# A change to a kernel

A Trainium2 kernel in Tile. Each change is traced through the code before it is run; then its result is given, and at the end why.

## The inputs

From the reference program:

~~~python
D_MODEL = 1024
BATCH = 1
SEQ = 256
DEPTH = 2
HEAD_DIM = 64
A_HEADS = 4
IDX_HEADS = 8
IDX_DIM = 64
DSA_TOPK_MAX = 256
DSA_IDX_SCALE = (IDX_HEADS ** -0.5) * (IDX_DIM ** -0.5)
B_HEADS = 4
MOBA_BLOCK = 256
MOBA_TOPK = 3
MOBA_Q_CHUNK = 64
C_HEADS = 8
Q_BLOCK = 128
D_FF = 2816
ROPE_THETA = 10000.0
RMS_EPS = 1e-6
A_WIDTH = A_HEADS * HEAD_DIM
B_WIDTH = B_HEADS * HEAD_DIM
C_WIDTH = C_HEADS * HEAD_DIM
MIX_WIDTH = A_WIDTH + B_WIDTH + C_WIDTH
IN_SIZES = (A_WIDTH, HEAD_DIM, HEAD_DIM, IDX_HEADS * IDX_DIM, IDX_DIM, IDX_HEADS,
            B_WIDTH, B_WIDTH, B_WIDTH,
            C_WIDTH, C_WIDTH, C_WIDTH, C_HEADS, C_WIDTH)
IN_WIDTH = sum(IN_SIZES)
CTX_LEN = 256
GRID_W = 64
N_EVEN = (DEPTH + 1) // 2
N_ODD = DEPTH // 2
EPS = 1e-6
ML_HEADS = 4
ML_DQK = 128
ML_DV = 128
ML_CHUNK = 64
ML_QK_W = ML_HEADS * ML_DQK
ML_W = ML_HEADS * ML_DV
ML_GATES = 4 * ML_HEADS
GLA_HEADS = 4
GLA_DK = 64
GLA_DV = 128
GLA_LR = 16
GLA_TAU = 16.0
GLA_CHUNK = 32
RW_HEAD = 64
def setup_inputs(seed=0):
    out = dict(first_inputs(seed))
    for name, value in second_inputs(seed + 1).items():
        if name != "x":
            out[name + "_2"] = value
    return out
def setup_inputs(seed=0):
    import zlib
    import numpy as np
    out = dict(_drawn_inputs(seed))
    spreads = {}
    factors = {'a_q_norm': 5.354,
     'a_k_norm': 4.771,
     'b_q_norm': 5.813,
     'b_k_norm': 6.247,
     'c_q_norm': 5.351,
     'c_k_norm': 4.983,
     'norm_g_2': 3.111,
     'ffn_conv_b_2': 8.0,
     'ev_conv_b_2': 200.0,
     'ev_gla_b_2': 5.902,
     'ev_head_g_2': 113.06,
     'rw_w1_2': 176.774,
     'rw_w2_2': 172.854,
     'rw_a0_2': 5.859,
     'rw_a1_2': 5.848,
     'rw_a2_2': 5.867,
     'rw_w0_2': 3.816}
    for name, (base, spread) in spreads.items():
        noise = np.random.default_rng([zlib.crc32(name.encode()), seed]).standard_normal(out[name].shape)
        drawn = base * np.exp(spread * noise) if base else spread * noise
        out[name] = jnp.asarray(drawn.astype(out[name].dtype))
    for name, factor in factors.items():
        out[name] = (out[name] * factor).astype(out[name].dtype)
    return out
~~~

## The kernel

This version passes the check below. Parts that the changes do not touch are left out, as marked.

~~~python
from contextlib import ExitStack, contextmanager, nullcontext
import numpy as np
import concourse.bass as bass
import concourse.tile as tile
from concourse import mybir
from concourse.masks import make_identity
F32 = mybir.dt.float32
F32R = mybir.dt.float32r
BF16 = mybir.dt.bfloat16
I32 = mybir.dt.int32
AF = mybir.ActivationFunctionType
ALU = mybir.AluOpType
AX = mybir.AxisListType
P = 128
D = 1024
NKC = 8
DFF = 2816
S = 256
EPS = 1e-6
# ... lines 20 to 74 left out
class Core:
    def __init__(self, ctx, tc, tables, vecs, vmap):
        self.tc = tc
        self.nc = tc.nc
        self.ctx = ctx
        self.cp = ctx.enter_context(self.pool("const", 1))
        self.xp = ctx.enter_context(self.pool("resid", 1))
        self.n = 0
        self.share = False
        self.ones = self.cp.tile([P, 1], F32, name="ones")
        self.nc.vector.memset(self.ones, 1.0)
        self.neghalf = self.cp.tile([P, 4], F32, name="neghalf")
        self.nc.vector.memset(self.neghalf, -0.5)
        self.rs = ctx.enter_context(self.pool("rsqrt", 2))
        self.ident = self.cp.tile([P, P], F32, name="ident")
        make_identity(self.nc, self.ident)
        self.tables, self.consts = tables, {}
        self.load_consts(self.cp, "all")
        self.vecs = self.cp.tile([P, vecs.shape[1]], F32, name="vecs")
        self.nc.sync.dma_start(self.vecs, vecs)
        self.vmap = vmap
# ... lines 96 to 106 stand in the diff
        t = pool.tile([P, CONST_W[group]], F32, name=f"consts_{group}")
        self.nc.sync.dma_start(t, self.tables[group])
# ... lines 109 to 114 left out
    def vec(self, name):
        a, n = self.vmap[name]
        return self.vecs[:, a:a + n]
    def early(self, mark):
        return self.tc.high_priority(max(0, self.tc.cur_priority - mark)) if mark is not None else nullcontext()
    def nm(self, s):
        self.n += 1
# ... lines 122 to 129 stand in the diff
        return self.psc.tile([P, 512], F32, tag="sc", name=self.nm("psc"))
    def ptr(self):
# ... lines 132 to 135 left out
    def psum(self, mm, sm, score=0, turn=0, out=0):
        with ExitStack() as st:
            self.pm, self.ps, self.psc, self.pst, self.pso = (
                st.enter_context(self.pool(self.nm("psum"), n, space=bass.MemoryType.PSUM)) if n else None
                for n in (mm, sm, score, turn, out))
            yield
    def fill(self, room):
        t, n = self.ident.bitcast(BF16), room.shape[1]
        for c in range(0, n, 2 * P):
            w = min(n - c, 2 * P)
            self.nc.tensor.matmul(room[:, c:c + w], t[:, :P], t[:, :w], start=True, stop=True)
    def psm(self):
        return self.ps.tile([P, 512], F32, tag="sm", name=self.nm("psm"))
    def rsqrt(self, x):
        v, n = self.nc.vector, int(np.prod(x.shape[1:]))
        y, u = (self.rs.tile([P, 64], F32, tag=t, name=self.nm(t))[:x.shape[0], :n] for t in ("rsy", "rsu"))
        if len(x.shape) == 3:
            y, u = (t.rearrange("p (a b) -> p a b", a=x.shape[1]) for t in (y, u))
        v.tensor_scalar(y.bitcast(I32), x.bitcast(I32), 1, None, op0=ALU.logical_shift_right)
        v.tensor_scalar(y.bitcast(I32), y.bitcast(I32), -1, 0x5f3759df, op0=ALU.mult, op1=ALU.add)
        for step in range(3):
            v.tensor_tensor(u, y, y, op=ALU.mult)
# ... lines 158 to 164 stand in the diff
        raw = raw.rearrange("p (k c) -> p k c", k=nk)
        self.last_load = self.nc.sync.dma_start(raw, ap.rearrange("(k p) c -> p k c", p=P))
        if rows:
            parts = [raw[:, k:k + nk // 2] for k in range(0, nk, nk // 2)]
        else:
            parts = [raw[:, :, c:min(c + P, ncol)] for c in range(0, ncol, P)]
        out = []
        for i, part in enumerate(parts):
            k, c = part.shape[1:]
            hi, lo = (self.wp.tile([P, 1024], F32R, tag=t, name=self.nm(t), bufs=self.wbufs[1])[:, :k * c]
                      .rearrange("p (k c) -> p k c", k=k) for t in ("hi", "lo"))
            self.split(hi, lo, part, self.nc.gpsimd if self.share and i else None)
            out.append((hi, lo))
        return out
    def mm3(self, out, wh, wl, xh, xl, start, stop):
        mm = self.nc.tensor.matmul
        mm(out, wh, xh, start=start, stop=False)
        mm(out, wh, xl, start=False, stop=False)
        mm(out, wl, xh, start=False, stop=stop)
    def dense_t(self, out, w, xs, k0=0, last=True):
        wh, wl = w
        nk = wh.shape[1]
        for i in range(nk):
            x = xs[k0 + i]
            self.mm3(out, wh[:, i], wl[:, i], x[0], x[1], k0 + i == 0, last and i == nk - 1)
    def dense_pair(self, w, m, xs, n):
        ps = [self.pmm()[:, :n] for _ in range(2)]
        k, nk = 0, len(xs)
# ... lines 193 to 198 left out
    def dense_tok(self, outs, pieces, xs, n):
        mm = self.nc.tensor.matmul
        for i, out in enumerate(outs):
            a = slice(i * P, (i + 1) * P)
            k, nk = 0, len(xs)
# ... lines 204 to 210 left out
    def pre(self, norm, x, src, g):
        nc = self.nc
        norm.add(src)
        nc.scalar.activation(x[0], src, AF.Copy, scale=g)
        nc.vector.scalar_tensor_tensor(x[1], src, g, _f(x[0]), op0=ALU.mult, op1=ALU.subtract)
    def token_sums(self, accs):
        ps, nt = self.psm(), accs[0].shape[1] // P
        for j, acc in enumerate(accs):
            for i in range(nt):
                self.nc.tensor.matmul(ps[:, j * nt + i:j * nt + i + 1], acc[:, i * P:(i + 1) * P], self.ones, start=True, stop=True)
        return ps[:, :nt * len(accs)]
# ... lines 222 to 247 stand in the diff
                self.pre(norm, xs[m], h[:, m], g[:, m:m + 1])
            else:
                norm.add(h[:, m])
        return (xs, norm.rstd()) if g is not None else None
class Norm:
    def __init__(self, C, N, pool=None):
        self.C, self.N, self.pool = C, N, pool or C.tp
        self.acc = None
    def add(self, src, eng=None):
        C, nc, N = self.C, self.C.nc, self.N
# ... lines 258 to 261 left out
        sq = C.tp.tile([P, C.width], F32, tag="sq", name=C.nm("sq"), bufs=C.squares)[:, :N]
        nc.scalar.activation(sq, src, AF.Square)
        (eng or nc.vector).tensor_tensor(self.acc, self.acc, sq, op=ALU.add)
    def columns(self):
        return self.C.rms(self.C.token_sums([self.acc]), self.C.tp)
    def rstd(self):
        col = self.columns()
        row = self.C.tp.tile([P, self.C.width], F32, tag="rrow", name=self.C.nm("rrow"), bufs=1)[:, :self.N]
        self.C.nc.vector.tensor_copy(row, self.C.spread(col))
        return col, row
class Update:
    def __init__(self, C, X, mv, n, seqs, last=False, room=None):
        self.C, self.X, self.gate, self.seqs, self.last = C, X, mv.t[n], seqs, last
        self.N, self.room = S * len(seqs), room
        self.accs, self.y = [], []
    def sum(self, j, eng, fill):
        C = self.C
        if j == len(self.accs):
            if self.room is None:
                acc = C.tp.tile([P, C.width], F32, tag=f"sum{j}", name=C.nm("sum"), bufs=1)[:, :self.N]
            else:
                acc = self.room[:, j * self.N:(j + 1) * self.N]
            self.accs.append(acc)
            return fill(self.accs[j])
        t = C.tp.tile([P, C.width], F32, tag="sq", name=C.nm("sq"), bufs=C.squares)[:, :self.N]
# ... lines 287 to 325 stand in the diff
    with C.pool(C.nm("ffn"), 1) as xp:
        return _first_ffn(C, h, wg, wu, wd, xs, rstd, gnext, norm, xp)
def _first_ffn(C, h, wg, wu, wd, xs, rstd, gnext, norm, xp):
    nc, N = C.nc, S
    ah = xp.tile([P, 22, N], F32R, tag="ah", name=C.nm("ah"))
    al = xp.tile([P, 22, N], F32R, tag="al", name=C.nm("al"))
# ... lines 332 to 338 stand in the diff
            nc.scalar.activation(t, t, AF.Silu)
            nc.gpsimd.tensor_tensor(t, t, rstd, op=ALU.mult)
            gate.append(t)
        for j, p in enumerate(C.dense_pair(wu, 2 * b, xs, N)):
            a = C.tp.tile([P, N], F32, tag="t1", name=C.nm("a"))
            nc.vector.tensor_tensor(a, p, gate[j], op=ALU.mult)
            C.split(ah[:, 2 * b + j], al[:, 2 * b + j], a)
# ... lines 346 to 349 left out
def _first_mixer(C, h, w_in, w_misc, w_out, l, xin, gnext, xp, tp):
    nc = C.nc
    xs, (rcol, rrow) = xin
    N = S
    NT = N // P
    C.share = True
    cos, sin, mask = C.cst("cos"), C.cst("sin"), C.cst("mask")
    headsel = C.cst("headsel")
    vec = lambda n: C.vec(f"{n}{l}")
# ... lines 359 to 382 left out
    def ssq(z, p):
        sq = tp.tile([P, N], F32, tag="zsq", name=C.nm("zsq"))
# ... lines 385 to 399 left out
        t = tp.tile([P, P], F32, tag="pg", name=C.nm("pg"), bufs=1)
# ... lines 401 to 416 left out
    def shared_keys(z):
# ... lines 418 to 430 left out
        def spread():
            for half, dst in ((0, T.ki), (64, T.ka)):
                pd = C.psm()
                nc.tensor.matmul(pd[:, :N], C.cst("dup")[half:half + 64], kk[half:half + 64], start=True, stop=True)
                for e in range(2):
                    nc.scalar.activation(dst[64 * e:64 * e + 64, e], pd[64 * e:64 * e + 64, :N], AF.Copy)
# ... lines 437 to 452 left out
        nc.scalar.activation(e, e, AF.Exp, scale=-1.0)
        nc.scalar.activation(e, e, AF.Ln, bias=1.0)
        nc.vector.scalar_tensor_tensor(x, x, 0.0, e, op0=ALU.min, op1=ALU.subtract)
        nc.vector.tensor_tensor_scan(cum, C.onesw(N)[fr], x, 0.0, op0=ALU.mult, op1=ALU.add)
# ... lines 457 to 471 left out
        pg = perm_gain(gain) if roped else None
# ... lines 473 to 510 left out
    def attend(nh, score, bias, vfun, c0, gate):
# ... lines 512 to 521 left out
                t = ts[hh] = tp.tile([P, NK], F32, tag="st", name=C.nm("st"), bufs=3)
# ... lines 523 to 544 left out
        for i in range(NT):
# ... lines 546 to 553 left out
            src = pt[:, :wide].rearrange("p (m t) -> p m t", t=P)[:, :nh // 2]
            if gate is not None:
                g = o_sb.rearrange("p (m t) -> p m t", t=P)
                nc.vector.scalar_tensor_tensor(g, gate[:, :, tok], 1.0, src, op0=ALU.add, op1=ALU.mult)
                src = g
# ... lines 559 to 564 left out
    def scaled(qr, term):
        def bias(t, p, i, hh):
# ... lines 567 to 591 left out
        t = tp.tile([P, NK], F32, tag="st", name=C.nm("st"), bufs=3)
# ... lines 593 to 624 left out
    C.share = False
    return out
class HeadTiles:
    def __init__(self, C, pool):
        nc = C.nc
        self.qc, self.kc, self.kb, self.ka, self.ki = (
            pool.tile([P, n, S], F32, name=name) for name, n in (("qc", 8), ("kc", 8), ("kb", 4), ("ka", 2), ("ki", 2)))
        for t in (self.qc, self.kc, self.kb, self.ka, self.ki):
            nc.gpsimd.memset(t, 0.0)
        for hh in range(8):
            r = slice(64 - 64 * (hh % 2), 72 - 64 * (hh % 2))
            nc.gpsimd.tensor_copy(self.qc[r, hh], C.cst("onehot")[r, hh:hh + 1].to_broadcast([8, S]))
def log_sigmoid(C, out, x, t):
    nc = C.nc
    nc.scalar.activation(t, x, AF.Abs)
    nc.scalar.activation(t, t, AF.Exp, scale=-1.0)
# ... lines 641 to 657 stand in the diff
                c0 = i * D + k * P
# ... lines 659 to 665 stand in the diff
class ModVecs:
    def __init__(self, C, mods):
        nc, parts, l = C.nc, mods.out, mods.l
        self.shift = {0: parts[0], 2: parts[3]}
        self.t = {}
        for n, i in ((0, 1), (1, 2), (2, 4), (3, 5)):
            t = C.cp.tile([P, NKC, 2], F32, tag=f"mv{l}{n}", name=C.nm("mv"))
            g = C.vec(f"norm_g{l}{n}").unsqueeze(2).to_broadcast([P, NKC, 2])
            nc.vector.scalar_tensor_tensor(t, parts[i], 1.0 if n % 2 == 0 else 0.0, g, op0=ALU.add, op1=ALU.mult)
            self.t[n] = t
def mod_in(C, X, seqs, mv, n, col, marks=(None,) * NKC):
    nc = C.nc
    N = S * len(seqs)
    row = C.spread(col)
    xs = C.xtiles(N)
# ... lines 681 to 695 left out
def _even_mixer(C, X, xs, I, mvec, total, xp, tp):
# ... lines 697 to 699 left out
    N = 2 * S
    NT = 4
# ... lines 702 to 704 left out
    def c512(name):
        return xp.tile([P, N], F32, tag="c512", name=C.nm(name), bufs=12)
# ... lines 707 to 722 left out
    nc.scalar.activation(zg, p, AF.Identity, bias=C.vec("ev_gate_bias"))
# ... lines 724 to 728 left out
    with pool("ev_gate") as gp:
# ... lines 730 to 735 left out
        def scans(out, x, op0, op1, init):
            sc = nc.vector.tensor_tensor_scan
# ... lines 738 to 746 left out
        for x, src in ((0, ar), (1, lf)):
# ... lines 748 to 755 left out
    for m, p in blocks(c_mq, 1024):
        cw = lambda i: C.vec(f"ev_conv_w{i}")[:, m:m + 1]
        t = c512("qk")
        nc.scalar.activation(t, p, AF.Identity, scale=cw(1), bias=C.vec("ev_conv_b")[:, m:m + 1])
# ... lines 760 to 763 left out
        nc.scalar.activation(th, t, AF.Tanh, scale=0.5)
        nc.vector.scalar_tensor_tensor(t, th, 1.0, t, op0=ALU.add, op1=ALU.mult)
        qk.append(t)
    mv = values(c_mv, "mv")
# ... lines 768 to 851 left out
    for m, p in blocks(c_mo, 512):
        t = c512("mo")
        nc.scalar.activation(t, p, AF.Tanh, scale=0.5)
        nc.vector.tensor_scalar(t, t, 0.5, 0.5, op0=ALU.mult, op1=ALU.add)
        mo.append(t)
    gqk = []
    for m, p in blocks(c_gq, 512):
        t = c512("gqk")
# ... lines 860 to 866 stand in the diff
        for m, p in blocks(c_gg, 512):
            t = c512("gg")
            nc.scalar.activation(t, p, AF.Tanh, scale=0.5)
            nc.vector.tensor_scalar(t, t, 0.5, 0.5, op0=ALU.mult, op1=ALU.add)
            nc.vector.tensor_tensor(t, p, t, op=ALU.mult)
            gg.append(t)
        return gg
    def first_half():
# ... lines 875 to 881 stand in the diff
    w2 = xp.tile([P, 512], F32, tag="w2", name="w2")
    nc.sync.dma_start(w2, I["ev_w2"])
    yg = xp.tile([P, NT, 4, P], F32, tag="ytok", name="yg", bufs=1)
    order = {0: (0, 1, 2, 3), 1: (1, 0, 3, 2)}
    mask01 = C.cst("mask01T")
    with pool("ev_gla") as gp:
        for cch in range(2):
            gq, gk = gqk[cch], gqk[2 + cch]
            prep = []
            for z in range(2):
# ... lines 892 to 898 left out
                sc = nc.vector.tensor_tensor_scan
# ... lines 900 to 932 left out
                st = [None] * NT
# ... lines 934 to 945 left out
                    nw = gp.tile([P, P], F32, tag=f"S{z}", name=C.nm("S"))
# ... lines 947 to 954 left out
            for j in range(2):
                hh = 2 * cch + j
                rr = slice(64 * j, 64 * j + 64)
                for i in range(NT):
                    a = slice(i * P, (i + 1) * P)
                    pa = C.psm()
                    for z in range(2):
                        qt, kt, st = prep[z]
# ... lines 963 to 968 left out
                    for z in range(2):
                        qt, kt, st = prep[z]
                        ops.append((am[:, z], gv[:, i, hh, :P]))
                        if st[i] is not None:
                            ops.append((qt[rr, a], st[i][rr]))
                    for n, (lhs, rhs) in enumerate(ops):
                        nc.tensor.matmul(po[:, :P], lhs, rhs, start=n == 0, stop=n == len(ops) - 1)
                    nc.scalar.activation(yg[:, i, hh], po[:, :P], AF.Copy)
# ... lines 977 to 983 stand in the diff
        if m % 2 == 0:
            ps = C.dense_pair(w_out[4 * P:], m, os[4:], N)
        nc.vector.tensor_tensor(y[m], ps[m % 2], y[m], op=ALU.add)
        update.add(y[m])
    return update.finish(total)
def conv_ffn(C, X, seqs, mv, l, w_up, w_down, rms, aside, out=None):
    N = S * len(seqs)
    xs = mod_in(C, X, seqs, mv, 2, rms[0], rms[2])
    with C.pool(C.nm("cffn"), 1) as xp, C.pool(C.nm("cffn_t"), 2) as tp:
        update = Update(C, X, mv, 3, seqs, out is not None)
        _conv_ffn(C, xs, seqs, l, w_up, w_down, N, xp, tp, aside, update)
        return update.finish(rms[1], out=out)
def _conv_ffn(C, xs, seqs, l, w_up, w_down, N, xp, tp, aside, update):
    nc = C.nc
    y = [xp.tile([P, N], F32, tag=f"y{m}", name=C.nm("y")) for m in range(NKC)]
    parts = [(0, 6), (6, 11)] if N > S else [(0, 11)]
    width = 2 * max(b - a for a, b in parts)
    lat0 = S * seqs.index(0)
    cw = lambda i, m: C.vec(f"ffn_conv_w{l}{i}")[:, m:m + 1]
    for pi, (b0, b1) in enumerate(parts):
        nk = 2 * (b1 - b0)
        ah = xp.tile([P, width, N], F32R, tag="ah", name=C.nm("ah"))[:, :nk]
        al = xp.tile([P, width, N], F32R, tag="al", name=C.nm("al"))[:, :nk]
        for b in range(b0, b1):
# ... lines 1008 to 1014 stand in the diff
                    c0 = S - lat0
                    tap(3, t[:, c0 + 1:c0 + S], pg[:, c0:c0 + S - 1])
                    tap(5, t[:, c0:c0 + S - 1], pg[:, c0 + 1:c0 + S])
                gt = t[:, lat0:lat0 + S].rearrange("p (r c) -> p r c", c=64)
                gp = pg[:, lat0:lat0 + S].rearrange("p (r c) -> p r c", c=64)
                for i in range(9):
                    if i == 4:
                        continue
                    dr, dc = i // 3 - 1, i % 3 - 1
                    span = lambda d, n: slice(max(0, -d), n - max(0, d))
# ... lines 1025 to 1040 stand in the diff
            else:
                nc.vector.tensor_tensor(y[m], pd, y[m], op=ALU.add)
            if pi == len(parts) - 1:
                update.add(y[m])
def rwkv_mixer(C, X, mv, I, rms, banks):
    with ExitStack() as st:
        keep = st.enter_context(C.pool("rw_keep", 1))
# ... lines 1048 to 1054 stand in the diff
            batches = []
            def prepare(g):
                batches.append(RwkvBatch(C, R, sp, tp, g))
# ... lines 1058 to 1073 left out
class RwkvTiles:
    def __init__(self, C, pool, dram, X, I):
        nc = C.nc
        t = lambda name, shape: pool.tile([P] + shape, F32, tag=name, name=name)
        self.r, self.vl = X[:, :, :S], X[:, :, S:]
        self.X = X
        self.xd, self.kd, self.vd = (dram.tile([P, NKC, n], F32, name=name) for name, n in (("xd", S), ("kd", 2 * S), ("vd", S)))
        self.tw = t("rtw", [2 * S])
        self.ta = t("rta", [2 * S])
        self.sg = t("rsg", [S])
        self.rows = [self.ta[r:r + 8] for r in (64, 96)]
        self.I = I
        self.hv = t("rhv", [3 * NKC])
        nc.vector.tensor_scalar(self.hv, C.vec("rw_bias"), 0.5, None, op0=ALU.mult)
        self.hk, self.omk = t("rhk", [NKC]), t("romk", [NKC])
        nc.vector.tensor_scalar(self.hk, C.vec("rw_kvec1"), 0.5, None, op0=ALU.mult)
        nc.vector.tensor_scalar(self.omk, C.vec("rw_kvec1"), -0.5, 1.0, op0=ALU.mult, op1=ALU.add)
        self.omu = t("romu", [6 * NKC])
        nc.vector.tensor_scalar(self.omu, C.vec("rw_mu"), -1.0, 1.0, op0=ALU.mult, op1=ALU.add)
        self.y, self.bv = self.r, self.vl
def rwkv_project(C, X, mv, I, R, pp, rms):
    nc = C.nc
    N = 2 * S
    seqs = (1, 0)
    row = C.spread(rms[0])
    h = pp.tile([P, NKC, N], F32, tag="h", name="rwh", bufs=1)
    for k in range(NKC):
        with C.early(rms[2][k]):
            t = C.tp.tile([P, C.width], F32, tag="sq", name=C.nm("modt"), bufs=C.squares)
            nc.vector.tensor_tensor(t, X[:, k], row, op=ALU.mult)
            for j, q in enumerate(seqs):
                a = slice(j * S, (j + 1) * S)
                nc.scalar.activation(h[:, k, a], t[:, a], AF.Identity, scale=mv.t[0][:, k, q:q + 1], bias=mv.shift[0][:, k, q:q + 1])
    nc.sync.dma_start(R.xd, X[:, :, S:])
    def mixed(i, t0, marks=(None,) * NKC):
# ... lines 1109 to 1142 left out
    held = [None]
    pn = C.psm()
    pnv = pn[:, :64].rearrange("p (i n) -> p i n", i=4)
    def key(m, p):
# ... lines 1147 to 1151 left out
        sq = pp.tile([P, N], F32, tag="ksq", name=C.nm("ksq"))
        nc.scalar.activation(sq, p, AF.Square, scale=C.vec("rw_kvec0")[:, m:m + 1])
# ... lines 1154 to 1168 left out
    xs = mixed(1, 0)
# ... lines 1170 to 1180 left out
    xs = mixed(4, 0)
# ... lines 1182 to 1185 left out
    xs = mixed(5, S)
    p = C.pmm()[:, :S]
    C.dense_t(p, C.wload(I["rw_g1"], NKC, P)[0], xs)
    nc.scalar.activation(R.sg, p, AF.Tanh, scale=0.5)
    nc.vector.tensor_scalar(R.sg, R.sg, 0.5, 0.5, op0=ALU.mult, op1=ALU.add)
class RwkvBatch:
    def __init__(self, C, R, sp, tp, g):
        self.C, self.R, self.sp, self.tp, self.g = C, R, sp, tp, g
        paired = lambda tag: [self.sp.tile([P, 2, 4, 2, 64], F32, tag=tag, name=C.nm(tag), bufs=4) for _ in range(2)]
        self.AL, self.AR = paired("AL"), paired("AR")
        self.XN = sp.tile([P, 2, 2, 2, 4, 64], F32, tag="XN", name=C.nm("XN"), bufs=2)
        self.BT = [self.stacked("BT", 4) for _ in range(2)]
        self.A12 = [self.stacked("A12", 4) for _ in range(2)]
        self.V = [self.stacked("V", 4, (64,)) for _ in range(2)]
        for t in self.AR + self.A12:
            C.nc.gpsimd.memset(t, 0.0)
        self.wc = sp.tile([P, 2, 4, 2, 2], F32, tag="wc", name=C.nm("wc"), bufs=2)
        self.w2 = sp.tile([P, 2 * P], F32, tag="w2", name=C.nm("w2"))
        self.a2 = sp.tile([P, 2 * P], F32, tag="a2", name=C.nm("a2"))
        cols = slice(2 * P * g, 2 * P * (g + 1))
        C.nc.sync.dma_start(self.w2, R.I["rw_w2"][:, cols])
        C.nc.sync.dma_start(self.a2[:64], R.I["rw_a2"][:, cols])
# ... lines 1208 to 1211 left out
    def stacked(self, tag, bufs, inner=(2, 64)):
        return self.sp.tile([P, 2, 2, 4] + list(inner), F32, tag=tag, name=self.C.nm(tag), bufs=bufs)
# ... lines 1214 to 1222 left out
        C, R, tp = self.C, self.R, self.tp
# ... lines 1224 to 1232 left out
        col = lambda n: C.vec(n)[:, m:m + 1]
# ... lines 1234 to 1250 left out
        nc.scalar.activation(W, G, AF.Exp, scale=-cdec)
        nc.scalar.activation(G, G, AF.Exp, scale=cdec)
# ... lines 1253 to 1260 left out
        nc.scalar.activation(ra, pa, AF.Tanh, scale=0.5, bias=R.hv[:, 2 * NKC + m:2 * NKC + m + 1])
        kf = tile("kf")
        nc.scalar.activation(kf, ra, AF.Identity, scale=R.hk[:, m:m + 1], bias=R.omk[:, m:m + 1])
        nc.scalar.activation(ra, ra, AF.Copy, scale=0.5, bias=0.5)
# ... lines 1265 to 1293 left out
        C, R, tp = self.C, self.R, self.tp
# ... lines 1295 to 1329 left out
        C, nc, V = self.C, self.C.nc, self.V[lat]
# ... lines 1331 to 1346 left out
        C, sp, tp = self.C, self.sp, self.tp
        nc = C.nc
        N = self.XN.rearrange("p q z l s t -> p (q z l s) t")
# ... lines 1350 to 1352 left out
        x = sp.tile([P, 32, 32], F32, tag="xs", name=C.nm("xs"))
# ... lines 1354 to 1366 left out
        C, tp, zt = self.C, self.tp, self.zt
        nc = C.nc
        N = self.XN.rearrange("p q z l s t -> p (q z l s) t")
# ... lines 1370 to 1389 left out
    def chain(self):
        C, R, tp = self.C, self.R, self.tp
        nc = C.nc
        mm = nc.tensor.matmul
# ... lines 1394 to 1396 left out
        whole = []
# ... lines 1398 to 1400 left out
        fill = lambda: C.fill(whole[0][:, P:])
# ... lines 1402 to 1411 left out
        for i in range(8):
# ... lines 1413 to 1415 left out
            last = i == 7
# ... lines 1417 to 1428 left out
                p = tp.tile([P, 2, 64], F32, tag="P", name=C.nm("P"))
# ... lines 1430 to 1461 left out
    def output(self):
        C, R, tp = self.C, self.R, self.tp
# ... lines 1464 to 1469 left out
        tile = lambda: tp.tile([P, 2 * S], F32, tag=f"s{2 * S}", name=C.nm("os"), bufs=3)
# ... lines 1471 to 1473 left out
        sq = half(tile())
# ... lines 1475 to 1485 left out
        rows = tp.tile([P, S], F32, tag=f"s{S}", name=C.nm("rows"), bufs=4)[:4]
        nc.scalar.activation(rows, pr[:4, :S], AF.Copy)
        pb, pg = half(C.psm()), half(C.psm())
# ... lines 1489 to 1497 left out
        nc.vector.tensor_tensor(y, o, pg, op=ALU.mult)
    def finish(self, X, mv, total):
        C, R, nc, w = self.C, self.R, self.C.nc, self.R.I["rw_w_o"]
# ... lines 1501 to 1508 left out
        early = NKC - 2
        xs = [(xhs[m // 4][:, m % 4 * S:(m % 4 + 1) * S].bitcast(F32R), xl[:, m * S:(m + 1) * S].bitcast(F32R)) for m in range(NKC)]
# ... lines 1511 to 1513 left out
        for pair in range(NKC // 2):
            raw = cut(raws[pair % 2][:, :early * 2 * P], early)
            nc.sync.dma_start(raw, w[:early * P, pair * 2 * P:(pair + 1) * 2 * P].rearrange("(k p) c -> p k c", p=P))
            for i in range(2):
                hi, lo = (cut(t[i][:, :early * P], early).bitcast(F32R) for t in (his, los))
                C.split(hi, lo, raw[:, :, i * P:(i + 1) * P])
                ps = C.ptr()[:, :S]
                C.dense_t(ps, (hi, lo), xs[:early])
                nc.scalar.activation(y[2 * pair + i], ps, AF.Copy)
        raw = cut(raws[0], 2)
        nc.sync.dma_start(raw, w[early * P:].rearrange("(k p) c -> p k c", p=P))
        hi, lo = (cut(t, 2).bitcast(F32R) for t in (hi2, lo2))
        C.split(hi, lo, raw)
        old = raws[1].rearrange("p (m n) -> p m n", m=NKC)
        nc.sync.dma_start(old, R.xd)
        self.output()
        for m in range(early, NKC):
            C.split(*xs[m], R.y[:, m])
        update = Update(C, old, mv, 1, (0,), room=raws[0])
        for m in range(NKC):
            ps = C.ptr()[:, :S]
            C.dense_t(ps, [t[:, :, m * P:(m + 1) * P] for t in (hi, lo)], xs[early:])
            nc.vector.tensor_tensor(y[m], ps, y[m], op=ALU.add)
            update.add(y[m])
        return update.finish(total[:, S // P:], X[:, :, S:])
def pack_vecs(inputs):
# ... lines 1540 to 1548 left out
        for nm in ("ffn1_norm", "mix_norm", "ffn2_norm"):
            add(f"{nm}{l}", inputs[nm][l])
        for nm in ("a_q_norm", "a_k_norm", "b_q_norm", "b_k_norm", "c_q_norm", "c_k_norm"):
# ... lines 1552 to 1561 left out
    rows = np.zeros(P, gb.dtype)
# ... lines 1563 to 1610 left out
INPUTS = ["xT", "ctxT", "consts_all", "consts_first", "consts_even", "consts_rwkv", "vecs", "ffn1_w_gate", "ffn1_w_up", "ffn1_w_down", "w_in", "w_misc", "w_out",
          "ffn2_w_gate", "ffn2_w_up", "ffn2_w_down", "w_mod", "c", "ev_w_in", "ev_misc", "ev_w2", "ev_w_out",
          "ffn_w_up", "ffn_w_down", "rw_rkv", "rw_w_o", "rw_w1", "rw_w2", "rw_a1", "rw_a2", "rw_g1", "rw_g2"]
def model(tc, I, out, vmap):
    chunks = lambda ap: ap.rearrange("(k p) t -> p k t", p=P)
    with ExitStack() as ctx:
        C = Core(ctx, tc, {g: I[f"consts_{g}"] for g in CONST_W}, I["vecs"], vmap)
        nc = C.nc
# ... lines 1619 to 1625 stand in the diff
            norm, xs = Norm(C, S), C.xtiles()
# ... lines 1627 to 1659 stand in the diff
            mv = ModVecs(C, mods)
        C.share = False
        rms = rwkv_mixer(C, X, mv, I, rms, banks)
        with C.psum(4, 4), C.main_pools(S):
            C.share = True
            conv_ffn(C, h, (0,), mv, 1, I["ffn_w_up"][1], I["ffn_w_down"][1], rms, 0, chunks(out))
def kernel(**inputs):
    import concourse.bacc as bacc
    from concourse.bass_utils import run_bass_kernel_spmd
    nc = bacc.Bacc("TRN2", target_bir_lowering=False, num_devices=1)
    laid, vmap = lay_out({k: np.asarray(v) for k, v in inputs.items()})
    arrays, aps = {}, {}
    for name in INPUTS:
        a = laid[name]
        arrays[f"in_{name}_dram"] = a
        aps[name] = nc.dram_tensor(f"in_{name}_dram", a.shape, mybir.dt.from_np(a.dtype), kind="ExternalInput").ap()
# ... lines 1676 to 1680 left out
~~~

## The check

Each version is built for the chip and then run in the instruction-level simulator with its race detector on. The run must end, and the outputs must be finite and agree with the reference within bounds. A version can fail by a data race, a semaphore race, a deadlock, NaN or inf, wrong values, a read of memory that it has not written, or a refusal by the build. The simulator fills memory that was never written with NaN and refuses most reads of bytes that still belong to an earlier tile. Tile gives a tile its slot at its first write; tiles of one tag take their slots in the order in which the code first writes them, while other ready work may be reordered; a deadlock over slots is found when the kernel is built.

## Change 1, to the kernel above

~~~diff
--- before.py
+++ after.py
@@ -96,11 +96,13 @@
     def pool(self, name, bufs, **kw):
         return self.tc.tile_pool(name=name, bufs=bufs, reuse_waits="tile", **kw)
     @contextmanager
-    def main_pools(self, width=2 * S, wbufs=(2, 4), xbufs=8, squares=3):
+    def main_pools(self, width=2 * S, wbufs=(2, 4), xbufs=(8,), squares=3, mods=0):
         with ExitStack() as st:
             self.wp = st.enter_context(self.pool(self.nm("weights"), 3))
             self.tp = st.enter_context(self.pool(self.nm("temps"), 2))
-            self.ap = st.enter_context(self.pool(self.nm("acts"), xbufs))
+            if mods:
+                self.mp = st.enter_context(self.pool(self.nm("mods"), mods))
+            self.aps = [st.enter_context(self.pool(self.nm("acts"), n)) for n in xbufs]
             self.width, self.wbufs, self.squares = width, wbufs, squares
             yield
     def load_consts(self, pool, group):
@@ -122,8 +124,8 @@
         return f"{s}_{self.n}"
     def pmm(self):
         return self.pm.tile([P, 512], F32, tag="mm", name=self.nm("pmm"))
-    def aside(self, n):
-        with self.tc.issue_after(self.last_load.ins):
+    def aside(self, n, act):
+        with self.tc.issue_after(self.last_load.ins), self.tc.issue_after(act.ins):
             for _ in zip(range(n), self.extra):
                 pass
     def pscore(self):
@@ -158,7 +160,7 @@
             v.scalar_tensor_tensor(u, u, -0.5, x, op0=ALU.mult, op1=ALU.mult)
             v.scalar_tensor_tensor(y if step < 2 else x, u, 1.5, y, op0=ALU.add, op1=ALU.mult)
     def split(self, hi, lo, src, eng=None):
-        self.nc.scalar.activation(hi, src, AF.Copy)
+        self.last_split = self.nc.scalar.activation(hi, src, AF.Copy)
         (eng or self.nc.vector).tensor_tensor(lo, src, _f(hi), op=ALU.subtract)
     def wload(self, ap, nk, ncol, rows=False):
         raw = self.wp.tile([P, 2048], F32, tag="raw", name=self.nm("raw"), bufs=self.wbufs[0])[:, :nk * ncol]
@@ -222,26 +224,27 @@
     def rms(self, total, pool):
         n = total.shape[1]
         col = pool.tile([P, n], F32, tag=f"rcol{n}", name=self.nm("rcol"), bufs=2)
-        self.nc.vector.tensor_scalar(col, total, 1.0 / D, EPS, op0=ALU.mult, op1=ALU.add)
-        self.nc.gpsimd.tensor_tensor(col, col, self.neghalf[:, :n], op=ALU.pow)
+        mean = self.nc.vector.tensor_scalar(col, total, 1.0 / D, EPS, op0=ALU.mult, op1=ALU.add)
+        power = self.nc.gpsimd.tensor_tensor(col, col, self.neghalf[:, :n], op=ALU.pow)
+        self.last_rms = mean.ins, power.ins
         return col
     def spread(self, col):
         pb, n = self.psm(), col.shape[1]
         for i in range(n):
             self.nc.tensor.matmul(pb[:, i * P:(i + 1) * P], col[:, i:i + 1].to_broadcast([P, P]), self.ident, start=True, stop=True)
         return pb[:, :n * P]
-    def xtile(self, n=S):
-        t = self.ap.tile([P, 2, self.width], F32R, tag="x", name=self.nm("x"))
+    def xtile(self, n=S, place=0):
+        t = self.aps[place].tile([P, 2, self.width], F32R, tag="x", name=self.nm("x"))
         return t[:, 0, :n], t[:, 1, :n]
     def xtiles(self, n=S):
-        return [self.xtile(n) for _ in range(NKC)]
+        return [self.xtile(n, k // 4 if len(self.aps) > 1 else 0) for k in range(NKC)]
     def residual(self, h, w, acts, alpha, g, aside=0, norm=None):
         norm = norm or Norm(self, S)
         xs = []
         for m in range(NKC):
             if m % 2 == 0:
                 ps = self.dense_pair(w, m, acts, S)
-                self.aside(aside)
+                self.aside(aside, self.last_split)
             self.nc.vector.scalar_tensor_tensor(h[:, m], ps[m % 2], alpha, h[:, m], op0=ALU.mult, op1=ALU.add)
             if g is not None:
                 xs.append(self.xtile())
@@ -287,39 +290,46 @@
         fill(t)
         eng.tensor_tensor(self.accs[j], self.accs[j], t, op=ALU.add)
     def add(self, y):
-        nc, k = self.C.nc, len(self.y)
-        square = lambda t: nc.scalar.activation(t, y, AF.Square)
-        self.sum(0, nc.vector, square)
+        k = len(self.y)
+        self.y.append(y)
+        self.sum(0, self.C.nc.vector, lambda t: self.C.nc.scalar.activation(t, y, AF.Square))
+        if k != NKC - 2:
+            for i in range(k if k < NKC - 2 else k - 1, k + 1):
+                self.gated(i)
+    def gated(self, k):
+        nc, y = self.C.nc, self.y[k]
         for j, q in enumerate(self.seqs):
             a = slice(j * S, (j + 1) * S)
             nc.scalar.activation(y[:, a], y[:, a], AF.Copy, scale=self.gate[:, k, q:q + 1])
         if not self.last:
-            self.sum(1, nc.gpsimd if k < NKC - 2 else nc.vector, square)
+            self.sum(1, nc.gpsimd if k < NKC - 2 else nc.vector, lambda t: nc.scalar.activation(t, y, AF.Square))
             self.sum(2, nc.vector, lambda t: nc.vector.tensor_tensor(t, y, self.X[:, k, :self.N], op=ALU.mult))
-        self.y.append(y)
     def finish(self, total=None, to=None, out=None):
         C, nc, N = self.C, self.C.nc, self.N
         to = self.X if to is None else to
         n = N // P
-        ps = C.token_sums(self.accs)
-        col = C.rms(ps[:, :n], C.tp)
-        row = C.spread(col)
+        col = C.rms(C.token_sums(self.accs[:1]), C.tp)
         rms, marks = None, []
-        if not self.last:
+        if self.last:
+            row = C.spread(col)
+        else:
             u = C.tp.tile([P, n], F32, tag="usum", name=C.nm("usum"))
             new = C.cp.tile([P, n], F32, tag=f"total{n}", name=C.nm("total"), bufs=2)
-            nc.vector.tensor_tensor(u, ps[:, n:2 * n], col, op=ALU.mult)
-            nc.vector.scalar_tensor_tensor(u, ps[:, 2 * n:], 2.0, u, op0=ALU.mult, op1=ALU.add)
+            ps = C.token_sums(self.accs[1:])
+            row = C.spread(col)
+            nc.vector.tensor_tensor(u, ps[:, :n], col, op=ALU.mult)
+            nc.vector.scalar_tensor_tensor(u, ps[:, n:], 2.0, u, op0=ALU.mult, op1=ALU.add)
             nc.vector.tensor_tensor(u, u, col, op=ALU.mult)
             nc.vector.tensor_tensor(u, u, total, op=ALU.add)
             nc.vector.tensor_scalar(new, u, 0.0, None, op0=ALU.max)
             rms = C.rms(new, C.cp), new, marks
-        for k, y in enumerate(self.y):
-            nc.vector.tensor_tensor(y, y, row, op=ALU.mult)
-            nc.gpsimd.tensor_tensor(to[:, k, :N], self.X[:, k, :N], y, op=ALU.add)
-            marks.append(C.tc.cur_priority)
-            if out is not None and k % 2:
-                nc.sync.dma_start(out[:, k - 1:k + 1], to[:, k - 1:k + 1, :N])
+        with C.tc.issue_after(C.last_rms[0]), C.tc.issue_after(C.last_rms[1]):
+            for k, y in enumerate(self.y):
+                nc.vector.tensor_tensor(y, y, row, op=ALU.mult)
+                nc.gpsimd.tensor_tensor(to[:, k, :N], self.X[:, k, :N], y, op=ALU.add)
+                marks.append(C.tc.cur_priority)
+                if out is not None and k % 2:
+                    nc.sync.dma_start(out[:, k - 1:k + 1], to[:, k - 1:k + 1, :N])
         return rms
 def first_ffn(C, h, wg, wu, wd, xin, gnext, norm=None):
     xs, (_, rstd) = xin
@@ -332,7 +342,7 @@
     for b in range(11):
         gate = []
         ps = C.dense_pair(wg, 2 * b, xs, N)
-        C.aside(b < 8)
+        C.aside(b % 2, C.last_split)
         for p in ps:
             t = C.tp.tile([P, N], F32, tag="t0", name=C.nm("t"), bufs=3)
             nc.vector.tensor_tensor(t, p, rstd, op=ALU.mult)
@@ -641,17 +651,17 @@
     nc.scalar.activation(t, t, AF.Ln, bias=1.0)
     nc.vector.scalar_tensor_tensor(out, x, 0.0, t, op0=ALU.min, op1=ALU.subtract)
 class Modulation:
-    def __init__(self, C, sc, w, l):
-        self.C, self.sc, self.w, self.l = C, sc, w, l
+    def __init__(self, C, c, room, w, l):
+        self.C, self.c, self.room, self.w, self.l = C, c, room, w, l
         self.out = [C.cp.tile([P, NKC, 2], F32, tag=f"mod{l}{i}", name=C.nm("mod")) for i in range(6)]
-    @staticmethod
-    def conditions(C, c, room):
+    def conditions(self, room):
+        nc, self.room = self.C.nc, room
         for q in range(2):
-            C.nc.sync.dma_start(room[:, 4 * q:4 * q + 4], c[q].partition_broadcast(P).rearrange("p (k n) -> p k n", n=S))
-        C.nc.scalar.activation(room, room, AF.Silu)
-        return [room[:, 4 * q:4 * q + 4] for q in range(2)]
+            nc.sync.dma_start(room[:, 4 * q:4 * q + 4], self.c[q].partition_broadcast(P).rearrange("p (k n) -> p k n", n=S))
+        nc.scalar.activation(room, room, AF.Silu)
     def steps(self):
         C, nc = self.C, self.C.nc
+        self.conditions(self.room)
         for i, out in enumerate(self.out):
             for k in range(NKC):
                 w = C.mp.tile([P, 4, S], F32, tag="wmod", name=C.nm("wmod"))
@@ -659,7 +669,7 @@
                 nc.sync.dma_start(w, self.w[c0:c0 + P].rearrange("p (k n) -> p k n", n=S))
                 for q in range(2):
                     t = C.mp.tile([P, 4, S], BF16, tag="modp", name=C.nm("modp"), bufs=1)
-                    nc.vector.scalar_tensor_tensor(t, w, 1.0, self.sc[q], op0=ALU.mult, op1=ALU.mult, accum_out=out[:, k, q:q + 1])
+                    nc.vector.scalar_tensor_tensor(t, w, 1.0, self.room[:, 4 * q:4 * q + 4], op0=ALU.mult, op1=ALU.mult, accum_out=out[:, k, q:q + 1])
                 if k == NKC - 1:
                     nc.vector.tensor_tensor(out, out, C.vec(f"b_mod{self.l}")[:, 8 * i:8 * i + 8].unsqueeze(2).to_broadcast([P, NKC, 2]), op=ALU.add)
                 yield
@@ -860,7 +870,7 @@
         nc.scalar.activation(t, p, AF.Copy, scale=64 ** -0.5 if m < 2 else 1.0)
         gqk.append(t)
     gv = values(c_gv, "gv")
-    os = [C.xtile(N) for _ in range(4)]
+    os = [C.xtile(N, 2) for _ in range(4)]
     head_out(ym, mo, 0)
     def gates():
         gg = []
@@ -875,7 +885,7 @@
         y = []
         for m in range(NKC):
             if m % 2 == 0:
-                y += [C.ap.tile([P, 2, C.width], F32, tag="x", name=C.nm("y"))[:, i] for i in range(2)]
+                y += [C.aps[0].tile([P, 2, C.width], F32, tag="x", name=C.nm("y"))[:, i] for i in range(2)]
                 ps = C.dense_pair(w_out[:4 * P], m, os, N)
             nc.scalar.activation(y[m], ps[m % 2], AF.Copy)
         return y
@@ -977,7 +987,7 @@
             if cch == 0:
                 gg = gates()
     y = first_half()
-    os += [C.xtile(N) for _ in range(4)]
+    os += [C.xtile(N, 2) for _ in range(4)]
     head_out(yg, gg, 4)
     update = Update(C, X, mvec, 1, (1, 0))
     for m in range(NKC):
@@ -1008,7 +1018,7 @@
             gate = []
             for m, pg in enumerate(C.dense_pair(w_up[:, :DFF], 2 * b, xs, N), 2 * b):
                 t = tp.tile([P, N], F32, tag="cv", name=C.nm("cv"), bufs=3)
-                nc.scalar.activation(t, pg, AF.Identity, scale=cw(4, m), bias=C.vec(f"ffn_conv_b{l}")[:, m:m + 1])
+                last = nc.scalar.activation(t, pg, AF.Identity, scale=cw(4, m), bias=C.vec(f"ffn_conv_b{l}")[:, m:m + 1])
                 def tap(i, dst, src):
                     nc.vector.scalar_tensor_tensor(dst, src, cw(i, m), dst, op0=ALU.mult, op1=ALU.add)
                 if N > S:
@@ -1025,16 +1035,16 @@
                     tap(i, gt[:, span(dr, 4), span(dc, 64)], gp[:, span(-dr, 4), span(-dc, 64)])
                 nc.scalar.activation(t, t, AF.Gelu_apprx_tanh)
                 gate.append(t)
-            C.aside(min(aside, 2))
+            C.aside(min(aside, 2), last)
             for m, (pu, t) in enumerate(zip(C.dense_pair(w_up[:, DFF:], 2 * b, xs, N), gate), 2 * b):
-                a = tp.tile([P, N], F32, tag="ca", name=C.nm("ca"))
+                a = C.tp.tile([P, N], F32, tag="t1", name=C.nm("ca"))
                 nc.vector.tensor_tensor(a, pu, t, op=ALU.mult)
                 C.split(ah[:, m - 2 * b0], al[:, m - 2 * b0], a)
         wd = w_down[2 * b0 * P:2 * b1 * P]
         for m in range(NKC):
             if m % 2 == 0:
                 ps = C.dense_pair(wd, m, [(ah[:, k], al[:, k]) for k in range(nk)], N)
-                C.aside(aside if pi == 0 else 1)
+                C.aside(aside if pi == 0 else 1, C.last_split)
             pd = ps[m % 2]
             if pi == 0:
                 nc.scalar.activation(y[m], pd, AF.Copy)
@@ -1048,7 +1058,7 @@
         C.load_consts(keep, "rwkv")
         dram = st.enter_context(C.pool("rw_dram", 1, space=bass.MemoryType.DRAM))
         R = RwkvTiles(C, keep, dram, X, I)
-        with banks, C.main_pools(xbufs=17):
+        with banks, C.main_pools(xbufs=(17,)):
             with C.pool("rw_proj", 2) as pp:
                 rwkv_project(C, X, mv, I, R, pp, rms)
         with C.psum(3, 3, turn=2), C.pool("rw_scan", 1) as sp, C.pool("rw_scan_t", 2) as tp:
@@ -1619,7 +1629,7 @@
         X = C.xp.tile([P, NKC, 2 * S], F32, tag="X", name="X")
         h = X[:, :, S:]
         nc.sync.dma_start(h, chunks(I["xT"]))
-        with C.pool("mods", 2) as C.mp, C.pool("tables_first", 1) as cp, C.psum(2, 1, 2, 1, 2), C.main_pools(S, xbufs=9, squares=2):
+        with C.pool("tables_first", 1) as cp, C.psum(2, 1, 2, 1, 2), C.main_pools(S, xbufs=(9,), squares=2, mods=2):
             C.load_consts(cp, "first")
             C.heads = HeadTiles(C, cp)
             g = C.vec("ffn1_norm0")
@@ -1627,33 +1637,32 @@
             for m in range(NKC):
                 C.pre(norm, xs[m], h[:, m], g[:, m:m + 1])
             xin = xs, norm.rstd()
-            sc = Modulation.conditions(C, I["c"], X[:, :, :S])
-            mods = Modulation(C, sc, I["w_mod"][0], 0)
+            mods = Modulation(C, I["c"], X[:, :, :S], I["w_mod"][0], 0)
             C.extra = mods.steps()
             ffn = lambda n, l, x, g, norm=None: first_ffn(C, h, *(I[f"ffn{n}_w_{w}"][l] for w in ("gate", "up", "down")), x, g, norm)
             mixer = lambda l, x: first_mixer(C, h, I["w_in"][l], I["w_misc"][l], I["w_out"][l], l, x, C.vec(f"ffn2_norm{l}"))
             xin = mixer(0, ffn(1, 0, xin, C.vec("mix_norm0")))
             xin = ffn(2, 0, xin, C.vec("ffn1_norm1"))
             xin = mixer(1, ffn(1, 1, xin, C.vec("mix_norm1")))
-            mv = ModVecs(C, mods)
-            nc.sync.dma_start(X[:, :, :S], chunks(I["ctxT"]))
-            with C.pool("ctx_sum", 1) as sp:
+            with C.pool("conds", 1) as sp:
+                mods.conditions(sp.tile([P, NKC, S], F32, name="cond"))
+                nc.sync.dma_start(X[:, :, :S], chunks(I["ctxT"]))
                 norms = [Norm(C, S, sp), Norm(C, S)]
                 for k in range(NKC):
                     norms[0].add(X[:, k, :S])
                 ffn(2, 1, xin, None, norms[1])
+                mv = ModVecs(C, mods)
                 ps = C.token_sums([norm.acc for norm in norms])
             total = C.cp.tile(list(ps.shape), F32, tag=f"total{ps.shape[1]}", name=C.nm("total"), bufs=2)
             nc.vector.tensor_copy(total, ps)
             col = C.rms(total, C.cp)
         banks = ExitStack()
         banks.enter_context(C.psum(4, 4))
-        with C.main_pools(xbufs=12):
+        with C.main_pools(xbufs=(4, 4, 4)):
             xs = mod_in(C, X, (1, 0), mv, 0, col)
             rms = even_mixer(C, X, xs, I, mv, total)
-        with C.main_pools(), C.pool("mods1", 1) as C.mp:
-            sc = Modulation.conditions(C, I["c"], C.mp.tile([P, NKC, S], F32, name="cond"))
-            mods = Modulation(C, sc, I["w_mod"][1], 1)
+        with C.main_pools(mods=1):
+            mods = Modulation(C, I["c"], C.mp.tile([P, NKC, S], F32, name="cond"), I["w_mod"][1], 1)
             C.extra = mods.steps()
             C.share = True
             rms = conv_ffn(C, X, (1, 0), mv, 0, I["ffn_w_up"][0], I["ffn_w_down"][0], rms, 6)
~~~

### Trace

**Step 1. The hunks.**
1. `main_pools`: `xbufs` is a tuple of pools `aps`; `mp` opens here when `mods`.
2. `aside` takes `act` and adds a second `issue_after`.
3. `split` records `last_split`.
4. `rms` records `last_rms`; `xtile` takes `place`; `xtiles` uses `k // 4`; `residual` passes `last_split`.
5. `Update.add` delays `gated(6)`; `finish` calls `token_sums` twice (tag "sm") and puts the last loop under `issue_after`.
6. `_first_ffn`: `aside(b % 2)` for `aside(b < 8)`.
7. `Modulation`: `conditions` is a method that rebinds `self.room`; `steps` calls it first.
8. Even mixer: both `os` groups use pool 2, `y` uses pool 0, tag "x".
9. `_conv_ffn`: `last` passed to `aside`; `a` moves to `C.tp`, tag "t1".
10. RWKV `xbufs=(17,)`.
11. `model`: `mods` pools, new `cond` tile, `ctxT` load and `ModVecs` moved, `xbufs=(4, 4, 4)`.

**Step 2. Slots of tag "x" in the even mixer.** `xs[0..3]` take pool 0, `xs[4..7]` pool 1, the first `os` pool 2; each pool has 4 slots. Code order is:
- `os = [C.xtile(N, 2) ...]`, `head_out(ym, mo, 0)`
- `gates()`, the last visible projection
- `y = first_half()`
- `os += ...`, `head_out(yg, gg, 4)`

Does `y` wait on something behind it? `first_half` makes a tile at m = 0, 2, 4, 6, so four tiles in pool 0. They need `xs[0..3]` released, and the last visible reader is `blocks(c_gg, 512)` in `gates()`, earlier in the code. `os[4..7]` need `os[0..3]` released. Their reader is `C.dense_pair(w_out[:4 * P], m, os, N)`, last at m = 6, whose evacuation into `y[6]`, `y[7]` needs only the fourth slot of pool 0. No cycle forms. The bodies of `blocks` and `head_out` are left out. Space is 12 × 4 KiB as before.

**Step 3. How many modulation steps run before `ModVecs`.** `steps` yields 6 × 8 = 48 times. `zip(range(n), self.extra)` draws from `range` first, so it advances exactly n steps. Before, the gate loops of the first three FFNs gave 8 each; `ModVecs` stood after three FFNs and two mixers, so 24 from gate loops had to be completed by `residual(..., aside)` calls. Now each FFN gives 5 (b = 1, 3, 5, 7, 9), and `ModVecs` stands after four FFNs: 20 from gate loops.

Let r be the steps of one FFN residual (4 × aside) and s those of one mixer. The passing code needs 24 + 3r + 2s ≥ 48; the new code needs 20 + 4r + 2s ≥ 48. With r ≥ 4 the first implies the second: r = 8, s = 0 gives 52, and r = 4, s = 6 gives 48. With r = 0 the count could stop at 44 and leave `mods.out[5]` unfinished. The aside arguments (lines 346 to 349, and the mixer's tail) are left out, so the printed lines show no shortfall. Layer 1's counts are unchanged.

**Step 4. Who writes `room` before it is read.** The generator's first advance, at b = 1 of the first FFN, runs `self.conditions(self.room)`: two DMAs fill `room[:, 0:4]` and `room[:, 4:8]` of `X[:, :, :S]`, then Silu in place. The first `scalar_tensor_tensor` follows in the code. Do later steps read context data? `mods.conditions(sp.tile(...))` sets `self.room` to `cond` before `dma_start(X[:, :, :S], ctxT)`, and each step evaluates `self.room[:, 4 * q:4 * q + 4]` when traced. Steps traced in the last FFN read `cond`, which is fully written. Earlier steps read `X`, and the `ctxT` load is a tracked write after those reads. `ModVecs` reads `mods.out`, not `self.room`.

For layer 1, `cond` comes from `C.mp` with one slot and is first written at the first `aside`, `min(6, 2)` steps at b = 0. `last_load` is set by then by the preceding `dense_pair`.

**Step 5. The new ordering edges.** `issue_after(act.ins)` touches ScalarE instructions traced inside the block; the only one is the Silu. `last_split` and `last` are both traced before the block, so each edge points backwards in code order. In `finish`, `last_rms` is the second `rms` when not last, the first otherwise. The loop's VectorE multiplies follow `mean`, and the GpSimd adds follow `power`. Do `mean` or `power` depend on the loop? They read `new`, built from `ps`, `col`, `total`; none is written in the loop. `mean` goes to VectorE before `power` on GpSimd, and neither waits on the loop, so no cycle arises.

**Step 6. `Update.add` by hand.** NKC − 2 = 6.
- k = 0: `range(0, 1)`, `gated(0)`.
- k = 3: `gated(3)`.
- k = 5: `gated(5)`.
- k = 6: no call.
- k = 7: `range(6, 8)`, `gated(6)`, `gated(7)`.

Each chunk is gated once. The Square for sum 0 reads `y` before the in-place scale in every case. The lambda in `gated` binds the local `y = self.y[k]`. At k = 0 `sum(0)`, `sum(1)`, `sum(2)` append `accs` in order 0, 1, 2. Between `add(y[6])` and `add(y[7])` callers write only `y[7]`; in the even mixer these are two halves of one tile, disjoint bytes. The arithmetic equals the old version.

**Step 7. PSUM in `finish`.** Three "sm" tiles are drawn: sums A, sums B, spread C. RWKV's `finish` under `C.psum(3, 3, turn=2)` has 3 slots, the others 4. A is released after `mean`; B is read after `col`; C's matmuls need `col` only. `token_sums(accs[1:])` puts `accs[1]` in columns 0..n−1 and `accs[2]` in n..2n−1, matching `ps[:, :n]` and `ps[:, n:]`; n = 4 gives 8 columns, n = 2 gives 4. Each VectorE instruction has one PSUM input, the limit the Trainium skill states in "PSUM — Partial Sum Buffer". `row` stays live into `mod_in`'s `spread`, which draws another slot; A and B are free by then.

**Step 8. `a` in `C.tp`, tag "t1".** Two slots, 2 KiB each at N = 512. `nc.vector.tensor_tensor(a, pu, t, ...)` writes it, `split` reads it, and it is released. It is the only visible "t1" user in that scope.

**Step 9. Space.** In the first section `cond` adds 8 × 256 × 4 = 8 KiB per partition during the last FFN. The mixer's pools are closed by then, and the FFN holds `ah` and `al`, 44 KiB. In the conv FFN "ca" leaves `cffn_t` and "t1" enters `temps`, 4 KiB each way; `mods1` becomes `mods` with the same tags. Splitting twelve slots into three pools changes no sum. Totals cannot be formed, since the constant widths are left out. `banks` still opens before `main_pools`, and `mp` closes with `main_pools` after its last traced step.

**Step 10. Forecast.** No printed line gives a certain fault. The open risks rank: first a build refusal for the extra 8 KiB; second a slot deadlock in the three small pools through unseen readers; third a step count under 48. The riskiest new access is the modulation step reading `self.room` after the context load, closed by `mods.conditions(sp.tile([P, NKC, S], F32, name="cond"))` standing before that DMA. The version is expected to pass.

Verdict before the run: it passes the check (chance of passing: 72 in 100).

### Result

The version deadlocked.

~~~text
DeadlockException: Deadlock detected!
Tile y_2837_16346 (needed by I-16384, InstActivation from kernel.py::890) is waiting for a slot of tag 'x' of pool 'acts_2387' (bufs=4); all of that tag's slots are held by y_2819_16266, y_2820_16267, y_2828_16306, y_2829_16307.
Tile hi_2915_16638 (needed by I-16640, InstActivation from kernel.py::163) is waiting for a slot of tag 'hi' of pool 'weights_2385' (bufs=4); all of that tag's slots are held by hi_2889_16521, hi_2891_16525, hi_2902_16578, hi_2904_16582.
Tile pmm_2886_16517 (needed by I-16529, InstMatmult from kernel.py::183) is waiting for a slot of tag 'mm' of pool 'psum_2383' (bufs=4); all of that tag's slots are held by pmm_2839_16348, pmm_2840_16349, pmm_2848_16388, pmm_2849_16389.
If the tiles on a line above must be live at the same time, raise bufs= for their tag or give some of them another tag.
  line 1686, in kernel: with tile.TileContext(nc) as tc:
~~~

## Trying a fix

The message's first line is the root: y_2837 waits for tag 'x' of a pool with bufs=4, held by y_2819, y_2820, y_2828 and y_2829. In `first_half` the `tile(...)` call stands inside the comprehension over `range(2)`, so each even m makes two tiles, eight in all, not the four that step 2 counts. The changed `C.aps[0]` offers four. All y tiles stay live until `update.finish`, so m = 4 finds no slot. Its evacuation cannot run; the third line shows pmm_2839, pmm_2840, pmm_2848 and pmm_2849 holding the four banks that pmm_2886 wants. The 'hi' wait likely follows from the blocked matmuls. A repair must supply eight slots. Pool 1 has four, freed with pool 0's when `xs` is done; pool 2 still holds `os`.

~~~diff
--- before.py
+++ after.py
@@ -886,5 +886,5 @@
         for m in range(NKC):
             if m % 2 == 0:
-                y += [C.aps[0].tile([P, 2, C.width], F32, tag="x", name=C.nm("y"))[:, i] for i in range(2)]
+                y += [C.aps[m // 4].tile([P, 2, C.width], F32, tag="x", name=C.nm("y"))[:, i] for i in range(2)]
                 ps = C.dense_pair(w_out[:4 * P], m, os, N)
             nc.scalar.activation(y[m], ps[m % 2], AF.Copy)
~~~

With `m // 4`, m = 0 and 2 put four tiles in pool 0, and m = 4 and 6 put four in pool 1. Both pools held only `xs`, whose last visible reader is in `gates()`. The second `os` group reuses pool 2 after `first_half` has read the first. Slots and bytes stay at twelve of 4 KiB. The remaining risk is a fault the deadlock hid, such as too few modulation steps; it does not look likely. Chance of passing: 88 in 100.

The patched version passed the check.

The run confirms that four slots in each of pools 0 and 1 cure the fault, with no explicit ordering edge added; the patched version was not run on a chip. It gives up pool 1 standing free of `y`. "A repair must supply eight slots" is too strong: each two halves could share one tile, `t[:, i]`, so four slots would do by the printed lines. That `xs` is last read in `gates()`, and so frees both pools before `first_half`, rests on the body of `blocks`, which is left out. That the 'hi' wait follows from the matmuls was a guess, not tested alone.

## Why change 1 failed

The rule comes from the code and the message: tiles live at the same time cannot outnumber the slots of their tag. Before the change `xbufs=12` protected the comprehension, since 8 `y` and 4 `os` tiles fitted once `xs` was released. In the failing version the first tiles are last read in the final loop of `finish`, behind `row`, which needs the squares of all eight. The dependencies are unsatisfiable on any schedule.

On a chip. The build stops while the instructions are being ordered, so no program exists and nothing reaches a chip.

The trace in hindsight. Step 2 visited the place and miscounted: "`first_half` makes a tile at m = 0, 2, 4, 6, so four tiles in pool 0." It took one tile per pair, without checking that `tile(...)` stands inside the comprehension and runs for each `i`. It also never asked when `y` is released; the loop `for k, y in enumerate(self.y)` in `finish` answers that.

Other statements fall with the count. In step 2, `y[6]` and `y[7]` are the seventh and eighth tiles, so they need more than "the fourth slot", and "No cycle forms" is false. In step 6, they are not "two halves of one tile" but lie in separate tiles, in the patched version too; the arithmetic finding there stands. In step 10, the slot deadlock was certain from printed lines, not a risk "through unseen readers", so "No printed line gives a certain fault" is false as well.

The other two risks that step 10 ranks, the extra 8 KiB and a step count under 48, did not fail the check in the patched version.

To carry over. When a shared pool is split into smaller pools, count the `tile()` calls actually executed for each pool, including those inside comprehensions. A tile is live until its last access, read or write: compare the largest number of one tag live at the same time with that pool's slots, not with the old total.
